# A change to a kernel

A Trainium2 kernel in raw Bass. Each change is traced through the code before it is run; then its result is given, and at the end why.

## The inputs

From the reference program:

~~~python
D_MODEL = 1024
BATCH = 1
SEQ = 256
DEPTH = 2
CHUNK = 64
EPS = 1e-6
ROPE_BASE = 10000.0
RET_HEADS = 4
RET_DIM = 128
RET_VDIM = 128
ATT_HEADS = 8
ATT_DIM = 64
ATT_LEFT_CHUNKS = 8
REL_CLIP = 128
REL_SIZE = CHUNK - 1 + REL_CLIP + 1
SB_HEADS = 16
SB_DIM = 64
SB_BLOCK = 128
N_EXPERTS = 16
N_GROUPS = 4
TOP_K = 2
D_EXPERT = 512
N_EVEN = (DEPTH + 1) // 2
N_ODD = DEPTH // 2
RET_W = RET_HEADS * RET_DIM
RET_VW = RET_HEADS * RET_VDIM
ATT_W = ATT_HEADS * ATT_DIM
EVEN_IN = 2 * RET_W + 2 * RET_VW + 3 * ATT_W
EVEN_MIX = RET_VW + ATT_W
EVEN_SPLITS = (RET_W, 2 * RET_W, 2 * RET_W + RET_VW, 2 * RET_W + 2 * RET_VW,
               2 * RET_W + 2 * RET_VW + ATT_W, 2 * RET_W + 2 * RET_VW + 2 * ATT_W)
SB_W = SB_HEADS * SB_DIM
ODD_IN = 3 * SB_W
HEAD_DIM = 64
ROPE_DIM = HEAD_DIM // 4
ROPE_THETA = 500000.0
Q_BLOCK = 128
FOX_HEADS = D_MODEL // (2 * HEAD_DIM)
NSA_HEADS = D_MODEL // (2 * HEAD_DIM)
NSA_KV_GROUPS = 2
NSA_HPG = NSA_HEADS // NSA_KV_GROUPS
def setup_inputs(seed=0):
    out = dict(first_inputs(seed))
    for name, value in second_inputs(seed + 1).items():
        if name != "x":
            out[name + "_2"] = value
    return out
def setup_inputs(seed=0):
    import zlib
    import numpy as np
    out = dict(_drawn_inputs(seed))
    spreads = {}
    factors = {'att_q_norm_g': 8.0,
     'att_k_norm_g': 3.837,
     'ev_cmp_pos_k_2': 29.431,
     'ev_cmp_pos_v_2': 4.089,
     'od_lambda_2': 8.0,
     'od_subln_g_2': 64.0,
     'att_rel_bias': 3.241}
    for name, (base, spread) in spreads.items():
        noise = np.random.default_rng([zlib.crc32(name.encode()), seed]).standard_normal(out[name].shape)
        drawn = base * np.exp(spread * noise) if base else spread * noise
        out[name] = __import__('jax').numpy.asarray(drawn.astype(out[name].dtype))
    for name, factor in factors.items():
        out[name] = (out[name] * factor).astype(out[name].dtype)
    return out
~~~

## The kernel

This version passes the check below. Parts that the changes do not touch are left out, as marked.

~~~python
import concourse.bass as bass
from concourse import mybir
from contextlib import ExitStack
import numpy as np
F32 = mybir.dt.float32
F32R = mybir.dt.float32r
I32 = mybir.dt.int32
ALU = mybir.AluOpType
ACT = mybir.ActivationFunctionType
AX = mybir.AxisListType
S, D = 256, 1024
TB = S // 128
# ... lines 13 to 16 left out
HD = 64
EXPERTS, GROUPS, PER_GROUP, D_EXP = 16, 4, 4, 512
D_FF = 2816
EVEN_IN, ODD_IN, EV_IN, OD_IN = 3584, 3072, 2848, 3072
# ... lines 21 to 34 left out
MEM_ORDER = [("k", 0), ("v", 0), ("v", 1), ("k", 1)]
# ... lines 36 to 39 left out
    def __init__(self, sem, at=0):
        self.sem, self.at, self.n = sem, at, 0
# ... lines 42 to 86 left out
    def group(name, evac, width=512, then=lambda: None):
# ... lines 88 to 159 left out
def build(nc, a, out):
# ... lines 161 to 163 left out
    with ctx:
        places = {}
        def sb(name, shape, dt=F32):
            places[name] = nc.sbuf_base
            return ctx.enter_context(nc.sbuf_tensor(name, shape, dt))
        def rounded(name, columns):
            return nc.alloc_sbuf_tensor_at(name + "_rounded", [128, columns], F32R, offset=places[name])
        def sem(name):
            return ctx.enter_context(nc.semaphore(name))
# ... lines 173 to 177 left out
        NB = sb("normed", [128, TB, D])
# ... lines 179 to 186 left out
        CS = sb("constants", [128, a["consts"].shape[1]])
        GM = sb("feature_gains", [128, 12, KD])
        MOD = sb("modulation", [128, 2, 48])
# ... lines 190 to 197 left out
        SCR = sb("scratch", [128, 8, 384])
        ST = sb("small", [128, 320])
# ... lines 200 to 210 left out
        SHIFT = sb("row_shifts", [128, 8])
# ... lines 212 to 219 left out
        ident, ones = CS[:, 0:128], CS[:, 256:384]
        before = CS[:, 128:256]
        strict = CS[:, 128:512]
        upto = CS[:, 512:640]
        after = CS[:, 640:768]
# ... lines 225 to 244 left out
        SCRF = SCR[:, :, :].rearrange("p a n -> p (a n)")
        PS = ctx.enter_context(nc.psum_tensor("banks", [128, 8, 512], F32))
        B = [PS[:, i, :] for i in range(8)]
# ... lines 248 to 265 left out
        turned = sem("transposed")
# ... lines 267 to 271 left out
        vec_done, act_done = sem("vec_done"), sem("act_done")
# ... lines 273 to 275 left out
        scores_ready, shifted, probs_ready = sem("scores_ready"), sem("scores_shifted"), sem("probs_ready")
        probs_scaled, probs_turned = sem("probs_scaled"), sem("probs_transposed")
        probs_copied = [sem("probs_copied_by_act"), sem("probs_copied_by_dve")]
        values_ready, out_high, out_split = sem("weighted_values"), sem("attention_out_high"), sem("attention_out_split")
# ... lines 280 to 293 left out
        cmp_pe, cmp_act, cmp_dve = sem("compress_pe"), sem("compress_act"), sem("compress_dve")
# ... lines 295 to 369 left out
        TAIL = PR[:, TB * EV_IN:]
        CT, VC, VB, KC = TAIL[:, 0:256], TAIL[:, 256:384], TAIL[:, 384:896], TAIL[:, 896:926]
# ... lines 372 to 374 left out
        PCT = TAIL[:, 926:1182]
# ... lines 376 to 379 left out
        JUNK = [PR[:, 2048 + 512 * i:2560 + 512 * i] for i in range(4)]
        class Pairs:
            def __init__(self, name, P=None):
                self.name, self.wide = name, name[:2] == "ca"
                self.keys = [256, 256] if self.wide else [128, 256]
                self.width = sum(self.keys)
# ... lines 386 to 392 stand in the diff
            def item(self, i, P):
                name = self.name
                kind, p, b = name[:2], i, 0
                if name == "b0" and i >= 4:
                    kind, p, b = "nsa", (i - 4) // 2, (i - 4) % 2
                elif name == "b0":
                    kind = "fox"
                d = dict(kind=kind, p=p, b=b, out=p, k=p, opens=True, closes=True, heads=[])
                if kind == "a0":
                    d["k"] = 4 + p
                if kind == "nsa":
                    d.update(out=4 + p, k=4 + p, opens=b == 0, closes=b == 1)
                for e in range(2):
                    h, rows = 2 * p + e, slice(HD * e, HD * (e + 1))
                    own = slice(HD * e, HD * e + 8)
                    scores = []
                    for tb in range(TB):
# ... lines 410 to 419 left out
                        scores.append(one)
                    if kind == "a0":
                        masks = [bias[:, h, 0:128], bias[:, h, 128:384]]
                        v = [P[:, jb, 3072 + HD * h:3072 + HD * (h + 1)] for jb in range(TB)]
                    elif kind == "ca":
                        masks = [nomask, nomask]
                        v = [MV[int(name[2])][:, jb, HD * h:HD * (h + 1)] for jb in range(TB)]
                    else:
                        masks = causal
                        at = 1024 + HD * h if kind == "fox" else (2440, 2696)[b] + HD * (h // 4)
                        v = [P[:, jb, at:at + HD] for jb in range(TB)]
                    d["heads"].append(dict(scores=scores, masks=masks, v=v))
                return d
            def scores_bank(self, t, e):
                return B[2 * (t % self.score_sets) + e]
            def score_cols(self, tb):
# ... lines 436 to 446 stand in the diff
                return [(0, 0), (128, 128), (256, 256)]
            def out_bank(self, o):
                return B[self.out_banks[o % len(self.out_banks)]]
        PAIR_OUTS = {"a0": 4, "b0": 12, "ca0": 14, "ca1": 16}
        def small(ap, t):
            return ap[:, 4 * (t % 2):4 * (t % 2) + 4]
        def recips(t):
            return RC[:, 4 * (t % 4):4 * (t % 4) + 4]
        def diff_probs_at(t, i):
            at = (2 * (t % 2) + i) * 384
            return SCRF[:, at:at + 384]
        def diff_turned_at(t):
            return SCRF[:, 1536 + 384 * (t % 2):1920 + 384 * (t % 2)]
# ... lines 460 to 463 left out
        def _(eng):
# ... lines 465 to 475 left out
            def load_half(n, i, src, k):
                width = src.shape[-1]
                dst = half_of(slot(n), i, k * width).rearrange("p (k n) -> p k n", n=width)
                eng.dma_start(dst, src[:, i * k // 2:(i + 1) * k // 2, :]).then_inc(w_loaded[n % RING][i], 16)
# ... lines 480 to 500 left out
            def mem():
                kind, l = MEM_ORDER[loaded_mems[0]]
# ... lines 503 to 514 left out
            def experts(l):
# ... lines 516 to 522 left out
                with eng.Fori(0, PASSES) as g:
                    for i, (kind, e) in enumerate(PASS_ORDER):
                        for half in range(2):
                            n = base + 2 * i + half
                            src = expert_source(l, kind, g, e, half)
# ... lines 528 to 545 left out
            def feed_forward(l):
# ... lines 547 to 557 left out
                with eng.Fori(0, (FFN_STEPS - 1) // 2) as it:
                    for j in range(6):
                        n = base + 2 + j
                        src, k = source(j % 3, it * 2 + 1 + j // 3)
# ... lines 562 to 592 left out
            for j, (ts, _) in enumerate(st["ev_in"]):
                lo = 512 * EV_ORDER[j]
                width = min(512, EV_IN - lo)
# ... lines 596 to 619 left out
        def _(eng):
# ... lines 621 to 629 left out
            def products(dst, steps, start=True, stop=True, fresh=None, **kw):
                for i, ((lh, ll), (rh, rl)) in enumerate(steps):
                    if fresh is not None:
                        fresh(i)
                    first, last = start and i == 0, stop and i == len(steps) - 1
# ... lines 635 to 644 left out
            def stay_busy(bank, count):
                for _ in range(count):
                    eng.matmul(B[bank][:, :], FILL[:, :], FILL[:, :].unsqueeze(1).to_broadcast([128, 4, 128]),
                               start=True, stop=True, skip_group_check=True)
            def turn(name, source, busy=()):
                first, items = turns[name]
# ... lines 651 to 659 left out
            def turns_taken(name):
                first, items = turns[name]
                for e in range(2):
                    eng.wait_ge(turn_taken[e], (first + items) // 2)
# ... lines 664 to 762 left out
            def mem_steps(count, halves):
                for _ in range(count):
                    m, step = divmod(mem_at[0], 2 * KD)
                    (kind, l), t = MEM_ORDER[m], st["mem"][m]
# ... lines 767 to 771 left out
                    here = slice(i * 128, (i + 1) * 128)
                    left, right = (w[:, here], MEM_HT[l][:, k, :]) if kind == "k" else (MEM_HT[l][:, k, here], w)
                    mm = eng.matmul(halves[i], left, right, start=k == 0, stop=k == KD - 1)
                if step == 2 * KD - 1:
                    mm.then_inc(mem_used, 1)
            normed_n = [0]
            def turn_normed(name, busy=()):
                normed_n[0] += 1
                eng.wait_ge(normed, normed_n[0])
                turn(name, lambda i, tb: NB[:, tb, i * 128:(i + 1) * 128], busy)
# ... lines 782 to 834 stand in the diff
                for t in range(ATT_HEADS + 2):
                    if t < ATT_HEADS:
                        if t >= 2:
                            eng.wait_ge(diff_shifted, 4 * (t - 1))
                        for tb in range(TB):
                            n = 128 * (tb + 1)
                            for i in range(2):
                                rows = slice(HD * i, HD * (i + 1))
# ... lines 843 to 888 left out
            def experts_pass(m, P, G, wait_tile, exact):
                xg = [ap.rearrange("p (k n) -> p k n", k=KD) for ap in ((XG, XG) if exact else (XGH, XGL))]
                def tile_parts(kind, e, i):
                    parts = wait_tile(2 * PLACE[kind, e] + i)
# ... lines 893 to 908 left out
                def turn_hidden(e):
# ... lines 910 to 917 left out
                    mm.then_inc(m["turned"], 1)
# ... lines 919 to 1096 left out
            eng.wait_ge(out_split, PAIR_OUTS["a0"])
# ... lines 1098 to 1188 left out
            def within_ev(j):
                if j == 4:
# ... lines 1191 to 1194 left out
                    for i, at in enumerate((2056, 2184)):
                        for r in range(2):
                            for g in range(2):
                                for tb in range(TB):
                                    mm = eng.matmul(B[i][r * HD:(r + 1) * HD, g * 128 + tb * 64:g * 128 + (tb + 1) * 64],
                                                    P2[:, tb, at + g * HD:at + (g + 1) * HD],
                                                    ident.rearrange("p (m r) -> p r m", r=2)[:, r, :],
# ... lines 1202 to 1207 left out
            turns_taken("b0forget")
            eng.wait_ge(cmp_dve, 3)
            eng.matmul(B[2][:, 0:30], W2K, HC[:, 0:30], start=True, stop=True)
            for g in range(2):
                mm = eng.matmul(B[3][0:CMP_N, g * HD:(g + 1) * HD], HC[:, 30 + 15 * g:45 + 15 * g], W2V,
                                start=True, stop=True)
            mm.then_inc(cmp_pe, 1)
            def in_b0(t):
                if t == 0:
                    eng.wait_ge(cmp_act, 2)
                    eng.wait_ge(copied["act"], chunks[st["ev_in"][-1][1][-1]]["done"])
                    eng.matmul(B[6][:, 0:128], REP[0:CMP_N, :], VC[0:CMP_N, :], start=True, stop=True).then_inc(cmp_pe, 1)
                    for par in range(2):
                        for tb in range(TB):
                            for i in range(4):
                                h, at = 2 * i + par, 128 + (tb * 4 + i) * 16
                                mm = eng.matmul(B[6 + par][:, at:at + CMP_N],
                                                QK[HD * par:HD * (par + 1), 8 + i, tb * 128:(tb + 1) * 128],
                                                KC[HD * par:HD * (par + 1), (h // 4) * 15:(h // 4) * 15 + CMP_N],
                                                start=True, stop=True)
                    mm.then_inc(cmp_pe, 1)
                if t == 1:
                    eng.wait_ge(cmp_dve, 4)
            def first_b0(t):
                if t == 3:
                    eng.wait_ge(cmp_dve, 5)
                    for tb in range(TB):
                        mm = eng.transpose(B[2 + tb][:, 384:512], CP[:, tb, :], ident)
                    mm.then_inc(cmp_pe, 1)
                if t == 5:
                    eng.wait_ge(pct_copied, 1)
            eng.wait_ge(aux_loaded, 16 * 4)
            attention(Pairs("b0", P2), in_b0, first_b0)
            eng.wait_ge(out_split, PAIR_OUTS["b0"])
            project("ev_out")
            def cross(l):
                t, qs = st[f"caq{l}"]
                mem_steps(16, [B[2 + i][:, S:2 * S] for i in range(2)])
# ... lines 1246 to 1254 left out
                eng.wait_ge(out_split, PAIR_OUTS[f"ca{l}"])
# ... lines 1256 to 1261 left out
            def feed_forward(l):
# ... lines 1263 to 1268 left out
                def gate_up(wait, n, s, first, fresh=None):
                    for i in range(2):
# ... lines 1271 to 1274 left out
                        for f in range(2):
# ... lines 1276 to 1278 left out
                            for k in range(KD):
# ... lines 1280 to 1283 left out
                                mm = eng.matmul(both[:, 0, :], wl, HH[:, k, :], start=False, stop=k == KD - 1,
                                                skip_group_check=True)
                            mm.then_inc(*((weights_used, 1) if f else ((ffn_gate, ffn_up)[i], 1)))
                def down(wait, n, s, first, last):
# ... lines 1288 to 1334 left out
        def _(eng):
# ... lines 1336 to 1341 left out
            for dst, src in ((CS[:, :], a["consts"]), (GM[:, :, :], a["gains_fm"]), (ABF[:, :, :], a["ada_b_fm"])):
                eng.dma_start(dst, src).then_inc(consts_loaded, 16)
# ... lines 1344 to 1356 left out
            def high_features(k, count, taken=None):
# ... lines 1358 to 1360 left out
                eng.activation(HH[:, k:k + count, :], HT[:, k:k + count, :], ACT.Copy).then_inc(features_high, 1)
            def take_turned(name, dst, affine=None, split=False):
                first, items = turns[name]
                for i in range(items):
                    x = first + i
                    if x % 2 == 0:
                        eng.wait_ge(turned, x + 1)
# ... lines 1368 to 1379 left out
            def take_features(count, gain=lambda k: 1.0, first=0):
                for k in range(count):
                    features[0] += 1
                    eng.wait_ge(feature_turned, features[0])
                    eng.activation(HH[:, k, :], B[first + k % 4][:, 0:S], ACT.Copy, scale=gain(k)).then_inc(features_high, 1)
            def take_chunks(qs, dst):
                for i, q in enumerate(qs):
                    c = chunks[q]
                    if c["evac"] == "act":
                        eng.wait_ge(by_name[c["ready"][0]], c["ready"][1])
                        o = dst(i)
                        eng.activation(o, B[4 + q % 4][:, 0:o.shape[-1]], ACT.Copy).then_inc(copied["act"], 1)
            def take_project(name, dst, end=len(plan.splits), first=lambda j: None, then=lambda j: None):
                for j, (ts, qs) in enumerate(st[name]):
                    last = min(end, tiles[ts[1]]["split"] + 3)
# ... lines 1395 to 1402 left out
            def square(dst, src, at):
                sq[0] += 1
                eng.activation(dst, src, ACT.Square, accum_out=SS[:, at:at + 1]).then_inc(squares, 1)
# ... lines 1406 to 1427 left out
            def root_of(sums, part, to):
# ... lines 1429 to 1431 left out
                eng.activation(ROOT[:, to:to + 1], SS[:, sums:sums + 1], ACT.Sqrt, scale=1.0 / D,
                               bias=PART[:, part:part + 1]).then_inc(root_ready, 1)
# ... lines 1434 to 1447 left out
            def norm_whole_x(done):
                warm(ACT.Sqrt)
                for tb in range(TB):
# ... lines 1451 to 1453 left out
                    eng.activation(ROOT[:, 2 + tb:3 + tb], SS[:, 4 + tb:5 + tb], ACT.Sqrt, scale=1.0 / D, bias=EPS_[:, :])\
# ... lines 1455 to 1460 left out
                for j, (ts, _) in enumerate(st[name]):
                    splits(tiles[ts[1]]["split"] + 3)
                norm_rows(chunk_places(qs))
                norm_new_x(done)
            def await_ask():
                asked[0] += 1
# ... lines 1467 to 1473 stand in the diff
                                i = 2 * e + tb
                                eng.wait_ge(shifted, 4 * (u0 + t) + i + 1)
# ... lines 1476 to 1491 stand in the diff
                    between(t)
            def differences():
                n = ATT_HEADS
                for t in range(n + 3):
                    if t < n:
                        for i in range(2):
                            for tb in range(TB):
# ... lines 1499 to 1501 left out
                                eng.activation(p, p, ACT.Exp, scale=-1.0, bias=small(SHIFT, t)[:, x:x + 1],
                                               accum_out=small(SUMS, t)[:, x:x + 1]).then_inc(diff_probs, 1)
                    if 1 <= t <= n:
# ... lines 1505 to 1508 left out
                        eng.activation(diff_turned_at(h), B[4 + h % 2][:, 0:384], ACT.Copy).then_inc(diff_copied, 1)
# ... lines 1510 to 1521 left out
            def take_rows(G):
                for h in range(2):
                    eng.wait_ge(rows_gathered, G * 2 + (h + 1))
                    eng.activation(SLOT_ROWS[:, h * 512:(h + 1) * 512], B[4 + h][:, :], ACT.Copy).then_inc(rows_taken, 1)
# ... lines 1526 to 1531 left out
            def high_gathered(h):
                at = slice(h * 512, (h + 1) * 512)
                eng.activation(XGH[:, at], XG[:, at], ACT.Copy).then_inc(xg_high, 1)
            def experts_pass(m, P, G, l, y, used_at, high_at, exact):
# ... lines 1536 to 1546 left out
                def take_hidden(e):
                    eng.wait_ge(m["turned"], P * 4 + (e + 1))
# ... lines 1549 to 1616 left out
            def copy_ada(j, bank):
                eng.wait_ge(ada_used, 2 * (STRIPS.index(j) + 1))
                eng.activation(ACC[j % 2], B[bank][:, :], ACT.Copy).then_inc(ada_copied, 1)
            def take_mem(m, halves):
                kind, l = MEM_ORDER[m]
# ... lines 1622 to 1650 left out
            for j, (ts, qs) in enumerate(st["even_in"]):
                at = 512 * EVEN_ORDER[j]
                last = min(end, tiles[ts[1]]["split"] + 3)
# ... lines 1654 to 1707 left out
            for t in range(STICKS + 3):
                if t < STICKS:
# ... lines 1710 to 1713 left out
                    eng.activation(g, g, ACT.Exp, scale=-1.0).then_inc(*done.up())
# ... lines 1715 to 1721 left out
                if 2 <= t < STICKS + 2:
                    eng.wait_ge(stick_valued, t - 1)
                    eng.activation(HH[:, t - 2, :], B[6][:, 0:S], ACT.Copy).then_inc(stick_high, 1)
# ... lines 1725 to 1735 left out
            for j, (ts, qs) in enumerate(st["ev_in"]):
                lo = 512 * EV_ORDER[j]
                splits(first_split + (4, 6, 8, 10, 11, 12)[j])
                if j == 4:
                    eng.wait_ge(gates_summed, 1)
                    eng.activation(CT, B[2][:, 0:S], ACT.Copy).then_inc(gates_copied, 1)
                if j == 5:
                    eng.wait_ge(cmp_dve, 2)
                    eng.activation(ST[:, 60:120], ST[:, 60:120], ACT.Tanh, scale=0.7978845608028654).then_inc(cmp_act, 1)
# ... lines 1745 to 1749 left out
                if j == 2:
# ... lines 1751 to 1753 left out
                    eng.activation(SCR[:, 1, 0:16], SCR[:, 1, 0:16], ACT.Exp, scale=-1.0).then_inc(*done.up())
# ... lines 1755 to 1759 left out
            eng.activation(KC, B[2][:, 0:30], ACT.Copy).then_inc(*done.up())
            eng.activation(VC[0:CMP_N, :], B[3][0:CMP_N, 0:128], ACT.Copy).then_inc(cmp_act, 1)
            def in_b0(t):
                if t == 0:
                    eng.wait_ge(cmp_dve, 4)
                    eng.activation(CP, CP, ACT.Exp).then_inc(cmp_act, 1)
# ... lines 1766 to 1779 left out
            def feed_forward(l):
# ... lines 1781 to 1794 left out
                def high_hidden():
                    eng.activation(FHH, FHE, ACT.Copy).then_inc(ffn_high, 1)
# ... lines 1797 to 1844 left out
        def _(eng):
# ... lines 1846 to 1853 left out
            def wide(ap, *shape):
# ... lines 1855 to 1871 left out
            def take_turned(name, dst, affine=None, split=False):
                first, items = turns[name]
                for i in range(items):
# ... lines 1875 to 1877 left out
                    if x % 2 == 1:
                        eng.wait_ge(turned, x + 1)
# ... lines 1880 to 1891 left out
            def root(width):
                roots[0] += 1
                eng.wait_ge(root_ready, roots[0])
                eng.reciprocal(RSD[:, 0:width], ROOT[:, 0:width]).then_inc(*vec.up())
# ... lines 1896 to 1949 left out
            def add_normed(gain, places, done, new=True):
                seen = set()
                for i, (bank, h, tb) in enumerate(places):
# ... lines 1953 to 1956 left out
                    to = slice(h * 512, (h + 1) * 512)
                    V(NB[:, tb, to], B[bank][:, :], GB[:, gain, to], ALU.mult).then_inc(taken, 1)
                    if tb in seen:
# ... lines 1960 to 1964 left out
                        for x in range(2):
                            to = slice(x * 512, (x + 1) * 512)
                            eng.scalar_tensor_tensor(out=X[:, tb, to], in0=NB[:, tb, to], scalar=RSD[:, tb:tb + 1],
                                                     in1=X[:, tb, to], op0=ALU.mult, op1=ALU.add).then_inc(x_ready, 1)
                    seen.add(tb)
            def diagonal(tb):
                root_taken(2 + tb)
                eng.tensor_scalar(DIAG[:, tb, :], ident, RSD[:, 2 + tb:3 + tb], None, ALU.mult).then_inc(normed, 1)
# ... lines 1973 to 1989 left out
            def rotate(v, cos, sin, half, tmp):
                x1, x2 = v[..., 0:half], v[..., half:2 * half]
                for dst, x, f in ((tmp[0], x1, cos), (tmp[1], x2, sin), (tmp[2], x1, sin), (tmp[3], x2, cos)):
                    V(dst, x, f, ALU.mult).then_inc(*vec.up())
                settle()
                V(x1, tmp[0], tmp[1], ALU.subtract).then_inc(*vec.up())
                V(x2, tmp[2], tmp[3], ALU.add).then_inc(*vec.up())
# ... lines 1997 to 2003 stand in the diff
                        eng.reciprocal(r, small(SUMS, t - 1)).then_inc(*vec.up())
                        settle()
                        if d["kind"] == "nsa":
                            at = 6 * d["p"] + 1 + d["b"]
                            r2 = r.rearrange("p (e t) -> p t e", t=TB)
                            V(r2, r2, GT[:, :, at:at + 4:3], ALU.mult).then_inc(*vec.up())
                            settle()
                        for e in range(2):
                            for tb in range(TB):
# ... lines 2013 to 2036 stand in the diff
                    if t in ahead:
                        splits(at_split[0] + 1)
                    between(t)
            def differences():
                n = ATT_HEADS
                for t in range(n + 2):
                    if 1 <= t <= n:
                        h, r, sums = t - 1, recips(t - 1), small(SUMS, t - 1)
# ... lines 2045 to 2096 left out
            def ada_take(j, bank, at=0):
# ... lines 2098 to 2101 left out
                bank, to = B[bank], MOD[:, l, 4 * i:4 * i + 4]
# ... lines 2103 to 2106 left out
                else:
                    V(to, bank[:, at:at + 4], ABF[:, l, 4 * i:4 * i + 4], ALU.add).then_inc(mod_taken, 1)
# ... lines 2109 to 2114 left out
            def route(l):
# ... lines 2116 to 2118 left out
                V(sel.rearrange("p (t e) -> p t e", t=TB), sc.rearrange("p (t e) -> p t e", t=TB),
                  wide(RB[:, :].unsqueeze(1), 128, TB, EXPERTS), ALU.add).then_inc(*vec.up())
# ... lines 2121 to 2135 left out
                V(mark, gs, wide(best.unsqueeze(2), 128, TB, GROUPS), ALU.is_ge).then_inc(*vec.up())
# ... lines 2137 to 2145 left out
                V(hot, mark, wide(gid.unsqueeze(2), 128, TB, GROUPS), ALU.is_equal).then_inc(groups_chosen, 1)
# ... lines 2147 to 2173 left out
                for tb in range(TB):
                    V(G[tb], other[tb], own[tb], ALU.is_gt).then_inc(*vec.up())
                    V(E[tb], E[tb], wide(lower44.unsqueeze(1), 128, 4, 4, 4), ALU.mult).then_inc(*vec.up())
# ... lines 2177 to 2193 left out
                for tb in range(TB):
                    V(v4(wt)[:, tb], v4(wt)[:, tb], wide(hot[:, tb].unsqueeze(2), 128, 4, 4), ALU.mult).then_inc(*vec.up())
# ... lines 2196 to 2202 left out
                V(CMB[:, :, :], c4, wide(den.unsqueeze(2), 128, TB, PER_GROUP), ALU.mult).then_inc(plan_ready, 1)
# ... lines 2204 to 2222 left out
            def experts_pass(m, P, G, p, used_at, low_at, exact):
# ... lines 2224 to 2229 left out
                def hidden(e):
                    eng.wait_ge(m["silu"], P * 4 + (e + 1))
                    eng.wait_ge(m["used"], used_at(2 * PLACE["u", e] + 1))
                    if e >= 2:
                        eng.wait_ge(m["turned"], P * 4 + (e - 1))
# ... lines 2235 to 2329 left out
            eng.wait_ge(turned, turns["mem1"][0] + KD)
# ... lines 2331 to 2341 left out
            def in_even(j):
# ... lines 2343 to 2345 left out
                if j == 3:
                    eng.wait_ge(more_loaded, MORE)
                    eng.tensor_scalar(AG[:, 0:1], AG[:, 0:1], HD ** -0.5, None, ALU.mult).then_inc(*vec.up())
# ... lines 2349 to 2356 left out
                if j == 3:
                    eng.wait_ge(a0_squared, 4)
                    for x in range(2):
                        for tb in range(TB):
                            to = 16 * tb + 8 * x
# ... lines 2362 to 2412 left out
            eng.tensor_copy(stick_ident, ident).then_inc(*vec.up())
# ... lines 2414 to 2419 left out
            for t in range(STICKS + 3):
                if t >= 3:
                    eng.wait_ge(stick_high, t - 2)
                    V(HL[:, t - 3, :], B[6][:, 0:S], HH[:, t - 3, :].bitcast(F32), ALU.subtract).then_inc(stick_split, 1)
# ... lines 2424 to 2482 left out
            def in_ev(j):
# ... lines 2484 to 2487 left out
                if j == 1:
                    eng.wait_ge(copied["act"], chunks[st["ev_in"][0][1][1]]["done"])
                    V(zf, P2[:, :, 1536:1544], wide(FB[:, :].unsqueeze(1), 128, TB, 8), ALU.add).then_inc(*vec.up())
# ... lines 2491 to 2493 left out
                if j == 2:
# ... lines 2495 to 2498 left out
                    for tb in range(TB):
                        for i in range(4):
                            at = (2312, 2568)[i // 2] + HD * (i % 2)
                            eng.tensor_copy(KD4[:, tb, i, :].rearrange("p (r n) -> p r n", r=2),
                                            wide(P2[:, tb, at:at + HD].unsqueeze(1), 128, 2, HD)).then_inc(*vec.up())
# ... lines 2504 to 2513 left out
                if j == 4:
                    eng.wait_ge(cmp_pe, 1)
                    for i in range(2):
                        src = B[i][:, 0:256].rearrange("p (g c a) -> p a g c", g=2, a=8)
                        for hi in range(2):
                            dst = XS[i][:, 8 * hi:8 * hi + 8, 0:30].rearrange("p a (g c) -> p a g c", g=2)
                            eng.tensor_copy(dst, src[:, :, :, hi:hi + CMP_N]).then_inc(*vec.up())
# ... lines 2521 to 2540 left out
            eng.wait_ge(cmp_act, 1)
# ... lines 2542 to 2546 left out
            def in_b0(t):
                if t == 0:
                    eng.wait_ge(cmp_pe, 4)
                    for g in range(2):
                        V(VB[:, 256 * g:256 * (g + 1)].rearrange("p (n d) -> p n d", n=4),
                          wide(B[6][:, 64 * g:64 * (g + 1)].unsqueeze(1), 128, 4, HD),
                          wide(block_mask[:, 4 * g:4 * g + 4].unsqueeze(2), 128, 4, HD), ALU.mult).then_inc(*vec.up())
# ... lines 2554 to 2565 left out
                    V(CPh, CPh, wide(mx.unsqueeze(2), 128, 16, 16), ALU.subtract).then_inc(*vec.up())
                    settle()
                    eng.memset(CPh[:, :, CMP_N:16], 0.0).then_inc(cmp_dve, 1)
                if t == 1:
                    eng.wait_ge(cmp_act, 3)
                    for tb in range(TB):
                        V(CP4[:, tb], CP4[:, tb], wide(cmp_keep[:, tb].unsqueeze(1), 128, 8, 16), ALU.mult).then_inc(*vec.up())
# ... lines 2573 to 2582 left out
                    V(CPh, CPh, wide(sm.unsqueeze(2), 128, 16, 16), ALU.mult).then_inc(cmp_dve, 1)
# ... lines 2584 to 2597 left out
            def feed_forward(l):
# ... lines 2599 to 2601 left out
                def step(s, used_at, low_at, first=False):
# ... lines 2603 to 2613 left out
                    for f in range(2):
# ... lines 2615 to 2623 left out
                        V(FHE[:, f * S:(f + 1) * S], FSG[f], FUS[f], ALU.mult).then_inc(ffn_he, 1)
# ... lines 2625 to 2653 left out
            for i in range(2):
                V(SCR[:, i, 0:HD], lp[:, 2 * i, :], lp[:, 2 * i + 1, :], ALU.mult).then_inc(*vec.up())
# ... lines 2656 to 2684 left out
            nb = NB[:, :, :].rearrange("p t (h n) -> p t h n", n=128)
# ... lines 2686 to 2696 left out
        def _(eng):
            eng.wait_ge(scales_ready, 1)
            eng.dma_start(GB[:, 0:2, :], a["gate_bias"][0:2].partition_broadcast(128)).then_inc(gates_loaded, 16)
            for dst, src in ((AG[:, :], a["qk_gains"]),
# ... lines 2701 to 2703 left out
                eng.dma_start(dst, src).then_inc(more_loaded, 16)
# ... lines 2705 to 2788 left out
    at = np.clip(np.arange(S)[:, None] - np.arange(S)[None, :], -(CHUNK - 1), 128) + CHUNK - 1
# ... lines 2790 to 2806 left out
~~~

## The check

Each version is built for the chip and then run in the instruction-level simulator with its race detector on. The run must end, and the outputs must be finite and agree with the reference within bounds. A version can fail by a data race, a semaphore race, a deadlock, NaN or inf, wrong values, a read of memory that it has not written, or a refusal by the build. The simulator fills memory that was never written with NaN and refuses most reads of bytes that still belong to an earlier tile.

## Change 1, to the kernel above

~~~diff
--- before.py
+++ after.py
@@ -386,7 +386,9 @@
                 self.first, self.first_out, count, self.out_banks = {
                     "a0": (0, 0, 4, [2, 3]), "b0": (4, 4, 12, [6, 7]), "ca0": (16, 12, 2, [6, 7]),
                     "ca1": (18, 14, 2, [6, 7])}[name]
+                self.first_wide = {"ca0": 0, "ca1": 2}.get(name, 0)
                 self.score_sets = 1 if name == "a0" else 2
+                self.weight_sets = 2 if self.wide else 3
                 self.scale = 1.0 if name == "a0" else HD ** -0.5
                 self.idle = {"a0": (0, 0, 0, 0), "b0": (0, 0, 0, 0)}.get(name, (4, 11, 0, 0))
                 self.items = [self.item(i, P) for i in range(count)]
@@ -436,11 +438,13 @@
                 at = sum(self.keys[:tb])
                 return slice(at, at + self.keys[tb])
             def probs(self, t, e):
-                at = (2 * (t % 2) + e) * self.width
+                at = (2 * (t % self.weight_sets) + e) * self.width
                 return SCRF[:, at:at + self.width]
-            def turned(self, t, e):
-                at = 2048 + 512 * e if self.wide else 1536 + (2 * (t % 2) + e) * 384
+            def turned(self, e):
+                at = 2048 + 512 * e if self.wide else 2304 + 384 * e
                 return SCRF[:, at:at + self.width]
+            def turned_pair(self):
+                return SCRF[:, 2304:3072].rearrange("p (e n) -> p e n", e=2)
             def blocks(self):
                 if self.wide:
                     return [(tb * 256 + jb * 128, jb * 256 + tb * 128) for tb in range(TB) for jb in range(TB)]
@@ -782,53 +786,62 @@
             def attention(pairs, between=lambda t: None, first=lambda t: None):
                 n, u0, o0 = len(pairs.items), pairs.first, pairs.first_out
                 nb = len(pairs.out_banks)
+                def scores(t):
+                    if t >= pairs.score_sets:
+                        eng.wait_ge(shifted, 4 * (u0 + t - pairs.score_sets + 1))
+                    first(t)
+                    heads = pairs.items[t]["heads"]
+                    for tb in range(TB):
+                        last = len(heads[0]["scores"][tb]) - 1
+                        for i in range(last + 1):
+                            for e in range(2):
+                                mm = eng.matmul(pairs.scores_bank(t, e)[:, pairs.score_cols(tb)], *heads[e]["scores"][tb][i],
+                                                start=i == 0, stop=i == last)
+                                if tb == TB - 1 and i == last:
+                                    mm.then_inc(scores_ready, 1)
+                def turn_weights(t):
+                    for e in range(2):
+                        eng.wait_ge(probs_scaled, 2 * (u0 + t) + e + 1)
+                        if t >= 1 and pairs.wide and e:
+                            eng.wait_ge(probs_copied[1], pairs.first_wide + t)
+                        elif t >= 1:
+                            eng.wait_ge(probs_copied[0], u0 + t)
+                        p = pairs.probs(t, e)
+                        for src, dst in pairs.blocks():
+                            mm = eng.transpose(B[4 + e][:, dst:dst + 128], p[:, src:src + 128], ident)
+                        mm.then_inc(probs_turned, 1)
+                def weighted_values(t):
+                    d = pairs.items[t]
+                    eng.wait_ge(probs_copied[0], u0 + t + 1)
+                    if pairs.wide:
+                        eng.wait_ge(probs_copied[1], pairs.first_wide + t + 1)
+                    o = pairs.out_bank(d["out"])
+                    if d["opens"] and d["out"] >= nb:
+                        eng.wait_ge(out_split, o0 + d["out"] - nb + 1)
+                    joins = d["kind"] == "nsa"
+                    if joins and d["opens"]:
+                        eng.matmul(o[:, 0:S], VB[:, 128 * d["p"]:128 * (d["p"] + 1)], PCT, start=True, stop=False,
+                                   skip_group_check=True)
+                    for jb in range(TB):
+                        to = slice(128, 256) if jb and not pairs.wide else slice(0, 256)
+                        for e in range(2):
+                            part = pairs.turned(e)[:, 256 * jb:256 * jb + to.stop - to.start]
+                            mm = eng.matmul(o[HD * e:HD * (e + 1), to], d["heads"][e]["v"][jb], part,
+                                            start=jb == 0 and not joins, stop=jb == 1 and d["closes"],
+                                            skip_group_check=True)
+                    mm.then_inc(values_ready, 1)
+                scores(0)
                 for t in range(n + 2):
-                    if t < n:
-                        if t >= pairs.score_sets:
-                            eng.wait_ge(shifted, 4 * (u0 + t - pairs.score_sets + 1))
-                        first(t)
-                        heads = pairs.items[t]["heads"]
-                        for tb in range(TB):
-                            last = len(heads[0]["scores"][tb]) - 1
-                            for i in range(last + 1):
-                                for e in range(2):
-                                    mm = eng.matmul(pairs.scores_bank(t, e)[:, pairs.score_cols(tb)], *heads[e]["scores"][tb][i],
-                                                    start=i == 0, stop=i == last)
-                                    if tb == TB - 1 and i == last:
-                                        mm.then_inc(scores_ready, 1)
+                    if t + 1 < n:
+                        scores(t + 1)
+                    if 1 <= t <= n:
+                        if t <= 5:
+                            stay_busy(4, pairs.idle[min(t, 2)])
+                        turn_weights(t - 1)
                     if t >= 2:
-                        d, u = pairs.items[t - 2], u0 + t - 2
                         if t == n + 1:
                             stay_busy(0, pairs.idle[3])
-                        for e in range(2):
-                            eng.wait_ge(probs_copied[e], u + 1)
-                        o = pairs.out_bank(d["out"])
-                        if d["opens"] and d["out"] >= nb:
-                            eng.wait_ge(out_split, o0 + d["out"] - nb + 1)
-                        joins = d["kind"] == "nsa"
-                        if joins and d["opens"]:
-                            eng.matmul(o[:, 0:S], VB[:, 128 * d["p"]:128 * (d["p"] + 1)], PCT, start=True, stop=False,
-                                       skip_group_check=True)
-                        for jb in range(TB):
-                            to = slice(128, 256) if jb and not pairs.wide else slice(0, 256)
-                            for e in range(2):
-                                part = pairs.turned(t - 2, e)[:, 256 * jb:256 * jb + to.stop - to.start]
-                                mm = eng.matmul(o[HD * e:HD * (e + 1), to], d["heads"][e]["v"][jb], part,
-                                                start=jb == 0 and not joins, stop=jb == 1 and d["closes"],
-                                                skip_group_check=True)
-                        mm.then_inc(values_ready, 1)
-                    if 1 <= t <= n:
-                        u = u0 + t - 1
-                        if t <= 5:
-                            stay_busy(4, pairs.idle[min(t, 2)])
-                        for e in range(2):
-                            eng.wait_ge(probs_scaled, 2 * u + e + 1)
-                            if t >= 2:
-                                eng.wait_ge(probs_copied[e], u)
-                            p = pairs.probs(t - 1, e)
-                            for src, dst in pairs.blocks():
-                                mm = eng.transpose(B[4 + e][:, dst:dst + 128], p[:, src:src + 128], ident)
-                            mm.then_inc(probs_turned, 1)
+                        weighted_values(t - 2)
                     between(t)
                 stay_busy(4, pairs.idle[0])
             def differences(P):
@@ -1467,7 +1480,7 @@
                 eng.wait_ge(ask_act, asked[0])
             def attention(pairs, ahead=(), between=lambda t: None):
                 n, u0, o0 = len(pairs.items), pairs.first, pairs.first_out
-                for t in range(n + 2):
+                for t in range(n + 3):
                     if t < n:
                         for e in range(2):
                             for tb in range(TB):
@@ -1476,16 +1489,18 @@
                                 p = pairs.probs(t, e)[:, pairs.score_cols(tb)]
                                 eng.activation(p, p, ACT.Exp, scale=-1.0, bias=small(SHIFT, t)[:, i:i + 1],
                                                accum_out=small(SUMS, t)[:, i:i + 1]).then_inc(probs_ready, 1)
-                    if 1 <= t <= n:
-                        u = u0 + t - 1
-                        eng.wait_ge(probs_turned, 2 * u + 1)
-                        if t >= 3 or (pairs.wide and t >= 2):
-                            eng.wait_ge(values_ready, u if pairs.wide else u - 1)
-                        eng.activation(pairs.turned(t - 1, 0), B[4][:, 0:pairs.width], ACT.Copy)\
-                           .then_inc(probs_copied[0], 1)
-                    if t >= 2 and pairs.items[t - 2]["closes"]:
-                        d = pairs.items[t - 2]
-                        eng.wait_ge(values_ready, u0 + t - 1)
+                    if 2 <= t < n + 2:
+                        u = u0 + t - 2
+                        eng.wait_ge(probs_turned, 2 * u + (1 if pairs.wide else 2))
+                        if t >= 3:
+                            eng.wait_ge(values_ready, u)
+                        if pairs.wide:
+                            eng.activation(pairs.turned(0), B[4][:, 0:pairs.width], ACT.Copy).then_inc(probs_copied[0], 1)
+                        else:
+                            eng.activation(pairs.turned_pair(), PS[:, 4:6, 0:pairs.width], ACT.Copy).then_inc(probs_copied[0], 1)
+                    if t >= 3 and pairs.items[t - 3]["closes"]:
+                        d = pairs.items[t - 3]
+                        eng.wait_ge(values_ready, u0 + t - 2)
                         eng.activation(HH[:, d["k"], :], pairs.out_bank(d["out"])[:, 0:S], ACT.Copy).then_inc(out_high, 1)
                     if t in ahead:
                         splits(at_split[0] + 1)
@@ -1997,7 +2012,17 @@
                 settle()
             def attention(pairs, ahead=(), between=lambda t: None):
                 n, u0, o0 = len(pairs.items), pairs.first, pairs.first_out
-                for t in range(n + 3):
+                for t in range(n + 4):
+                    if t < n:
+                        for e in range(2):
+                            eng.wait_ge(scores_ready, 2 * (u0 + t) + e + 1)
+                            if t >= pairs.weight_sets:
+                                eng.wait_ge(probs_turned, 2 * (u0 + t - pairs.weight_sets) + e + 1)
+                            for tb in range(TB):
+                                i, at = 2 * e + tb, pairs.score_cols(tb)
+                                eng.tensor_tensor_reduce(pairs.probs(t, e)[:, at], pairs.scores_bank(t, e)[:, at],
+                                                         pairs.items[t]["heads"][e]["masks"][tb], -pairs.scale, 3.0e38,
+                                                         ALU.add, ALU.min, small(SHIFT, t)[:, i:i + 1]).then_inc(shifted, 1)
                     if 1 <= t <= n:
                         d, u, r = pairs.items[t - 1], u0 + t - 1, recips(t - 1)
                         eng.wait_ge(probs_ready, 4 * (u + 1))
@@ -2013,24 +2038,14 @@
                                 p = pairs.probs(t - 1, e)[:, pairs.score_cols(tb)]
                                 ins = eng.tensor_scalar(p, p, r[:, 2 * e + tb:2 * e + tb + 1], None, ALU.mult)
                             ins.then_inc(probs_scaled, 1)
-                    if t < n:
-                        for e in range(2):
-                            eng.wait_ge(scores_ready, 2 * (u0 + t) + e + 1)
-                            if t >= 2:
-                                eng.wait_ge(probs_turned, 2 * (u0 + t - 2) + e + 1)
-                            for tb in range(TB):
-                                i, at = 2 * e + tb, pairs.score_cols(tb)
-                                eng.tensor_tensor_reduce(pairs.probs(t, e)[:, at], pairs.scores_bank(t, e)[:, at],
-                                                         pairs.items[t]["heads"][e]["masks"][tb], -pairs.scale, 3.0e38,
-                                                         ALU.add, ALU.min, small(SHIFT, t)[:, i:i + 1]).then_inc(shifted, 1)
-                    if 1 <= t <= n:
-                        u = u0 + t - 1
+                    if pairs.wide and 2 <= t < n + 2:
+                        u = u0 + t - 2
                         eng.wait_ge(probs_turned, 2 * u + 2)
-                        if t >= 3 or (pairs.wide and t >= 2):
-                            eng.wait_ge(values_ready, u if pairs.wide else u - 1)
-                        eng.tensor_copy(pairs.turned(t - 1, 1), B[5][:, 0:pairs.width]).then_inc(probs_copied[1], 1)
-                    if t >= 3 and pairs.items[t - 3]["closes"]:
-                        d = pairs.items[t - 3]
+                        if t >= 3:
+                            eng.wait_ge(values_ready, u)
+                        eng.tensor_copy(pairs.turned(1), B[5][:, 0:pairs.width]).then_inc(probs_copied[1], 1)
+                    if t >= 4 and pairs.items[t - 4]["closes"]:
+                        d = pairs.items[t - 4]
                         eng.wait_ge(out_high, o0 + d["out"] + 1)
                         V(HL[:, d["k"], :], pairs.out_bank(d["out"])[:, 0:S], HH[:, d["k"], :].bitcast(F32), ALU.subtract)\
                             .then_inc(out_split, 1)
~~~

### Trace

1. The diff in order.
- Pairs init: adds `first_wide` (ca0 0, ca1 2) and `weight_sets` (2 wide, 3 otherwise).
- `probs` and `turned`: new layout in SCR. `turned` holds one copy, and `turned_pair` views columns 2304 to 3072.
- PE attention: `scores(0)` comes first. Each trip t is then `scores(t+1)`, `turn_weights(t-1)`, `weighted_values(t-2)`, `between(t)`. It touches score banks 0 to 3, banks 4/5 and the out banks.
- ACT attention: n+3 trips. The copy of item t-2 takes banks 4 and 5 together when not wide. HH copy of item t-3.
- DVE attention: n+4 trips. Shift first, then scaling, the wide-only copy of bank 5, then the split of item t-4.

2. SCR layout. SCR is 8*384 = 3072 columns. Narrow: probs reach (2*2+1)*384+384 = 2304, and turned is 2304 to 3072. Wide: probs reach 2048, and turned 2048+512*2 = 3072. Nothing overlaps or overruns.

3. Does a0 (u0=0, n=4, one score set) deadlock now that scores run ahead?
- PE `scores(0)` gives scores_ready 2. At t=0 `scores(1)` waits shifted 4, which DVE trip 0 gives from item 0.
- At t=1 `scores(2)` waits shifted 8. DVE trip 1 puts the shift first, needing scores_ready 4, already produced. `turn_weights(0)` waits probs_scaled 1 and 2, from DVE trip 1 after ACT's trip 0 exps.
- At t=2 `turn_weights(1)` waits probs_copied[0] >= 1. ACT trip 2 copies item 0 after probs_turned 2. `weighted_values(0)` waits the same 1.
- At t=4 `weighted_values(2)` waits out_split 1. DVE trip 4 gives it after out_high 1, which ACT trip 3 gives after values_ready 1.
- Last, t=5: `weighted_values(3)` needs probs_copied[0] 4. ACT trip 5 gives it after probs_turned 8 and values_ready 3. out_split 2 comes from DVE trip 5. The printed waits all complete.

4. Reuse of probs and the small columns.
- Shift of item t waits `probs_turned, 2 * (u0 + t - pairs.weight_sets) + e + 1`, so the transposes of item t-3 (or t-2 when wide) have read the slot.
- SUMS has two slots. ACT's exp of item t+1 waits `shifted` of item t+1, which DVE issues in trip t+1, after the reciprocal of item t-1 in trip t and its `settle()`.
- SHIFT of item t overwrites that of item t-2, whose exps DVE awaited through `probs_ready` in trip t-1. Both close.

5. The single turned buffer. ACT's copy of item t-2 overwrites item t-3 and waits `values_ready, u` with u = u0+t-2, so item t-3's product is done. The PE's rewrite of banks 4/5 waits `probs_copied[0], u0 + t`; when wide and e=1 it waits `probs_copied[1], pairs.first_wide + t`. Copies of [1] now happen only in ca0 (2 items) and ca1 (2 items), which matches bases 0 and 2. The narrow ACT copy waits probs_turned 2u+2, so both banks are complete. It reads `PS[:, 4:6, 0:384]` as three dims; the Trainium skill's advanced details page says one instruction may read several PSUM banks. ACT may read PSUM and write SBUF. Closed.

6. Wide deadlock test, n=2. DVE trip 1 shifts item 1 and scales item 0. PE trip 1 turns item 0. ACT and DVE trips 2 copy item 0. PE trip 2 turns item 1 after those copies, then multiplies item 0. Trips 3 copy item 1 after values_ready u, and PE trip 3 multiplies it. No cycle.

7. The hooks in b0 (u0=4, n=12, two score sets). `first_b0(3)` now runs inside PE trip 2 and waits cmp_dve 5. That comes from DVE's `in_b0(1)`, after its trip 1, which needs scores_ready 12 (`scores(1)`, PE trip 0), probs_ready 20 and cmp_act 3. None of these needs PE trip 2. The CP transposes go to B[2]/B[3] columns 384:512 after shifted 24, that is after item 1 was read out. `first_b0(5)` moves to PE trip 4 and waits pct_copied; that copy's lines are left out, so its trip cannot be checked.

8. What did `between(0)` order before the change? In `in_b0(0)` the PE does `eng.wait_ge(cmp_act, 2)`. Just before attention the PE writes `eng.matmul(B[2][:, 0:30], W2K, ...)` and `B[3][0:CMP_N, g * HD:...]`, with `mm.then_inc(cmp_pe, 1)`. ACT reads them: `eng.activation(KC, B[2][:, 0:30], ACT.Copy)` and then `eng.activation(VC[0:CMP_N, :], B[3][0:CMP_N, 0:128], ACT.Copy).then_inc(cmp_act, 1)`. The Tanh gave cmp_act 1, so this is cmp_act 2.
Before: scores of item 0 into B[0]/B[1], `between(0)` with the cmp_act 2 wait, and only then scores of item 1.

9. After: `scores(0)` writes B[0], B[1]. In trip t=0 `if t + 1 < n: scores(t + 1)` issues `scores(1)` ahead of `between(0)`. `scores_bank(1, e)` is B[2*(1%2)+e] = B[2], B[3]. `score_cols(0)` starts at column 0 with 128 keys. So `scores(1)` writes B[2][:, 0:128] and B[3][:, 0:128], the very columns ACT reads for KC and VC.

10. Is there another wait that orders this? In `scores(1)`, `t >= pairs.score_sets` is 1 >= 2, false, so no shifted wait. `first_b0(1)` matches neither 3 nor 5. `scores(0)` likewise has none. Between the B[3] matmuls and `attention(...)` stands only `eng.wait_ge(aux_loaded, 16 * 4)`, a DMA semaphore that says nothing about ACT. The cmp_dve 3 wait stands before the compress matmuls, so it cannot cover their readers. `in_b0(0)` waits cmp_act 2 only after `scores(1)` is in the queue. Nothing orders the PE writes against the ACT reads.

11. Effect. PE runs on its own stream, and ACT must be woken through cmp_pe before it can even begin the copies. PE meanwhile writes item 0's scores and then banks 2/3. Even where the bytes happened to survive, TensorE write against ScalarE read on one bank and quadrant is the collision named by the Trainium skill's PSUM page. KC and VC would hold item 1 scores in part. No cycle in the waits stops the run earlier, since a0 was shown to finish on its printed waits.

12. Weighing. The SCR layout, copy counters, shared turned buffer and wide case all hold. The fault is the lookahead: b0's item 1 scores are issued before the hook that protected B[2] and B[3]. It is unordered on every schedule, and is met at the start of b0. Wrong values could follow, but the race detector should report the overlap first. The forecast is a data race in PSUM between the PE's scores of item 1 and ACT's KC/VC copies.

Verdict before the run: it fails with a data race (chance of passing: 4 in 100).

### Result

The version failed with a data race.

~~~text
PsumBankConflict: PSUM bank conflict (core 0): PE WRITE(banks) and the earlier Activation READ(banks) both use PSUM bank 2, partitions 0-31, and nothing orders them: the earlier instruction is Activation instruction #906 and engine PE is only synchronized with Activation instructions through #903.
Prior Instruction I-9143 : ACT Activation wait:S[compress_pe]>=2 out=[dt.float32@projected_set+6592:[[7168, 128], [1, 30]]] in=[dt.float32@banks_set+1024:[[4096, 128], [1, 30]], 0, 1, 0] func=ActivationFunctionType.Copy  update:S[act_done]++1
Current Instruction I-5236 :  PE Matmult out=[dt.float32@banks_set+1024:[[4096, 128], [1, 128]]] in=[dt.float32@qk_features_set+1280:[[4096, 64], [1, 128]], dt.float32@qk_features_set+256:[[4096, 64], [1, 128]]] start_tensor_calc=True stop_tensor_calc=False tile_size=(64, 128) tile_position=(0, 0) 
~~~

## Trying a fix

Steps 8 to 10 found this. I-9143 is ACT's 30-column KC read of bank 2; I-5236 is PE's 128-column item 1 score. PE knows Activation only through #903, not #906. The repair needs `cmp_act` 2 before `scores(1)`; `first_b0(1)` supplies it and keeps item 0 ahead.

~~~diff
--- before.py
+++ after.py
@@ -1243,4 +1243,6 @@
                     eng.wait_ge(cmp_dve, 4)
             def first_b0(t):
+                if t == 1:
+                    eng.wait_ge(cmp_act, 2)
                 if t == 3:
                     eng.wait_ge(cmp_dve, 5)
~~~

ACT's VC copy gives `cmp_act` 2 after the KC copy and needs only `cmp_pe` 2, raised before attention, so the wait orders both reads before the writes to banks 2 and 3 and adds no cycle. The third increment follows PE's later products, so the count is safe. The main risk is a second lookahead fault in `cross`, where `mem_steps` uses banks 2 and 3 and the lines that call `attention` are left out. The `pct_copied` trip is likewise unprinted. Chance of passing: 77 in 100.

The patched version passed the check.

The pass confirms that the wait before `scores(1)` closes the fault and that `cross` and `pct_copied` hid no second one; the patched version was not run on a chip. It is a cure. Only `b0`'s item 1 scores lose overlap with the copies, and the wait kept in `in_b0(0)` is redundant. Before `attention(...)` the wait would also hold item 0.

## Why change 1 failed

The rule is on the Trainium skill's PSUM page: two engines on one bank and quadrant must be ordered, whichever columns they touch. It measured TensorE writes against ScalarE reads raising `PSUM_COLLISION`, with wrong data read, so a chip is exposed whenever the two overlap. Before the change, the `cmp_act` wait in `between(0)` stood ahead of item 1's scores and protected these banks.

The trace in hindsight. Steps 8 to 10 decided it and hold. The matching `B[3]`/`VC` pair follows from the printed lines, but the message does not name it. Step 11's corrupted KC and VC are a possible outcome that the run did not show, since the check stopped at the conflict. Step 7 left the trip of `pct_copied` open because its lines are left out; the patched version keeps that wait and the same loops and passed, so the simulator found no deadlock there. The same pass leaves no simulator objection to the layout, counters and wide case of steps 2 to 6.

To carry over. When a loop is changed to issue item t+1's matmuls before the hook `between(t)`, list each wait inside that hook and check which PSUM banks or SBUF bytes it was protecting from the work now issued ahead of it, and whether another wait still orders that work.
